# A change to a kernel

A Trainium2 kernel in Tile. Each change is traced through the code before it is run; then its result is given, and at the end why.

## The inputs

From the reference program:

~~~python
D_MODEL = 2048
BATCH = 1
SEQ = 512
DEPTH = 1
CHUNK = 64
PLE_DIM = 256
EPS = 1e-6
A_HEADS = 8
A_HEAD_DIM = 128
A_WIDTH = A_HEADS * A_HEAD_DIM
IDX_HEADS = 16
IDX_DIM = 64
TOPK_MAX = 256
R_HEADS = 8
R_KEY_DIM = 128
R_VAL_DIM = 128
R_WIDTH = R_HEADS * R_VAL_DIM
ROPE_BASE = 10000.0
N_BUCKETS = 32
MAX_DISTANCE = 128
SPLITS = (A_WIDTH, A_WIDTH, A_WIDTH, A_WIDTH,
          IDX_HEADS * IDX_DIM, IDX_DIM, IDX_HEADS,
          R_HEADS * R_KEY_DIM, R_HEADS * R_KEY_DIM,
          R_WIDTH, R_WIDTH,
          D_MODEL, D_MODEL)
IN_WIDTH = int(sum(SPLITS))
SPLIT_POINTS = tuple(int(s) for s in np.cumsum(SPLITS)[:-1])
kernel_name = 'hybrid_dsa_retention_gated_block'
_drawn_inputs = setup_inputs
def setup_inputs(seed: int = 0) -> dict:
    key = jax.random.key(seed)
    ks = jax.random.split(key, 14)
    f32 = jnp.float32
    x = jax.random.normal(ks[0], (BATCH, SEQ, D_MODEL), f32)
    p = jax.random.normal(ks[1], (DEPTH, BATCH, SEQ, PLE_DIM), f32)
    offsets = jax.random.randint(ks[2], (BATCH, 1), 0, 64) * CHUNK
    positions = (offsets + jnp.arange(SEQ)[None, :]).astype(jnp.int32)
    w_in = jax.random.normal(ks[3], (DEPTH, D_MODEL, IN_WIDTH), f32) * D_MODEL ** -0.5
    norm_gain = 1.0 + 0.02 * jax.random.normal(ks[4], (DEPTH, D_MODEL), f32)
    w_a_out = jax.random.normal(ks[5], (DEPTH, A_WIDTH, D_MODEL), f32) * A_WIDTH ** -0.5
    w_b_out = jax.random.normal(ks[6], (DEPTH, R_WIDTH, D_MODEL), f32) * R_WIDTH ** -0.5
    w_o = jax.random.normal(ks[7], (DEPTH, D_MODEL, D_MODEL), f32) * D_MODEL ** -0.5
    ret_gn_gain = 1.0 + 0.02 * jax.random.normal(ks[8], (DEPTH, R_WIDTH), f32)
    w_ple = jax.random.normal(ks[9], (DEPTH, PLE_DIM, D_MODEL), f32) * PLE_DIM ** -0.5
    w_ple_gate = jax.random.normal(ks[10], (DEPTH, D_MODEL, D_MODEL), f32) * D_MODEL ** -0.5
    rel_bias = 0.5 * jax.random.normal(ks[11], (N_BUCKETS, A_HEADS), f32)
    final_gain = 1.0 + 0.02 * jax.random.normal(ks[12], (D_MODEL,), f32)
    return {'x': x, 'p': p, 'positions': positions, 'w_in': w_in, 'norm_gain': norm_gain,
            'w_a_out': w_a_out, 'w_b_out': w_b_out, 'w_o': w_o, 'ret_gn_gain': ret_gn_gain,
            'w_ple': w_ple, 'w_ple_gate': w_ple_gate, 'rel_bias': rel_bias,
            'final_gain': final_gain}
def setup_inputs(seed=0):
    import zlib
    import numpy as np
    out = dict(_drawn_inputs(seed))
    spreads = {}
    factors = {'norm_gain': 4.383, 'ret_gn_gain': 8.0, 'rel_bias': 3.247, 'final_gain': 2.908}
    for name, (base, spread) in spreads.items():
        noise = np.random.default_rng([zlib.crc32(name.encode()), seed]).standard_normal(out[name].shape)
        drawn = base * np.exp(spread * noise) if base else spread * noise
        out[name] = __import__('jax').numpy.asarray(drawn.astype(out[name].dtype))
    for name, factor in factors.items():
        out[name] = (out[name] * factor).astype(out[name].dtype)
    return out
~~~

## The kernel

This version passes the check below. Parts that the changes do not touch are left out, as marked.

~~~python
import collections
import contextlib
import heapq
import math
import concourse.bass as bass
import concourse.tile as tile
from concourse import mybir
F32 = mybir.dt.float32
F32R = mybir.dt.float32r
BF = mybir.dt.bfloat16
I32 = mybir.dt.int32
AF = mybir.ActivationFunctionType
OP = mybir.AluOpType
L = 512
D = 2048
KT = D // 128
NH = 8
NT = L // 128
EPS = 1e-6
# ... lines 20 to 26 stand in the diff
PI_C = 0.00193500518798828125
PI_D = 2.0 * math.pi - PI_A - PI_B - PI_C
PI_CLAMP = 3.1415925
def block_kernel(tc, xT, pT, posb, posq, w_in, w_v, w_ik, w_a, w_b, w_o, w_ple, w_gate,
                 w_gt, w_pt, fgb, tab, gains, cst, dec, out, out_a, out_b):
    nc = tc.nc
    pe, dve, act, pool, sp = nc.tensor, nc.vector, nc.scalar, nc.gpsimd, nc.sync
    with contextlib.ExitStack() as ctx:
        cp = ctx.enter_context(tc.tile_pool(name="consts", bufs=1))
        up = ctx.enter_context(tc.tile_pool(name="slots", bufs=U_BUFS))
        bp = ctx.enter_context(tc.tile_pool(name="big", bufs=BIG_BUFS))
        wp = ctx.enter_context(tc.tile_pool(name="weights", bufs=W_BUFS))
        sm = ctx.enter_context(tc.tile_pool(name="small", bufs=8))
        pp = ctx.enter_context(tc.tile_pool(name="psum", bufs=8, space=bass.MemoryType.PSUM))
        dp = ctx.enter_context(tc.tile_pool(name="dram", bufs=1, space=bass.MemoryType.DRAM))
        if MANUAL:
            ctx.enter_context(tc.manual_schedule())
        def U(name, dt=F32):
            return up.tile([128, L], dt, name=name, tag="u")
        def B(name, dt=F32):
            return bp.tile([128, 1280], dt, name=name, tag="b")
        def P(name):
            return pp.tile([128, L], F32, name=name, tag="p")
        def S(name, n):
            return sm.tile([128, n], F32, name=name, tag=f"s{n}")
        def tok(t):
            return slice(128 * t, 128 * t + 128)
# ... lines 54 to 58 left out
        state = {"raw": 0, "split": 0, "rate": BG_RATE}
        in_raws = set()
        def raw(src, k0, nk, cols, plus=None):
            raws.append((src, k0, nk, cols, plus))
            return len(raws) - 1
        def block(src, chunks, cols=128):
            ids, k0 = [], 0
            for nk in chunks:
                ids.append(len(units))
                units.append((raw(src, k0, nk, cols), None, nk, cols))
                k0 += nk
            return ids
        def block_pair(s1, s2):
            b11, b12, b21, b22 = (s1, 0), (s2, 0), (s1, 8), (s2, 8)
            first = len(units)
            t = raw(*b12, 8, 128, b22)
            w11, w21, w22 = (raw(*b, 8, 128) for b in (b11, b21, b22))
            for r, plus in ((t, b11), (w11, b12), (w21, None), (w22, None), (t, w21), (t, None), (w11, None)):
                units.append((r, plus, 8, 128))
            return list(range(first, first + 7))
# ... lines 79 to 91 left out
                    t = wp.tile([128, 8, 128], F32, name="wraw", tag="wraw", bufs=RAW_BUFS)
# ... lines 93 to 111 left out
                    h, l = (view(wp.tile([128, 8, 128], F32R, name=n, tag=n), nk, cols) for n in ("wh", "wl"))
# ... lines 113 to 126 left out
        bg = collections.deque()
        soon = []
        tick = [0, 0]
        def later(n, f):
            if n <= 0:
                return f()
            tick[1] += 1
            heapq.heappush(soon, (tick[0] + n, tick[1], f))
# ... lines 135 to 148 left out
        def gemms(jobs, ahead=None, order=None, each=None):
            pss = [P(j[4]) for j in jobs]
# ... lines 151 to 173 left out
        PRODUCTS = ("s3", "a11", "a12", "s4", "s2", "a22", "s1")
        def gemm_pair(ids, X, done, late=False, each=None, e_raw=False):
# ... lines 176 to 207 left out
            for n, ks, end in runs:
# ... lines 209 to 213 left out
                for part in parts:
                    w, c = loaded[i][part], (ALL, LO)[part]
                    for k in ks:
                        pe.matmul(o[:, c], w[:, k], X[PRODUCTS[n]][k][:, c], start=(n < 4 and part == 0 and k == 0),
# ... lines 218 to 223 left out
                if end and each is not None:
                    each(n)
        def divide(t, src, sign):
            act.activation(t[:, LO], src, AF.Copy, scale=sign)
            if sign > 0:
                dve.tensor_sub(t[:, HI], src, t[:, LO].bitcast(F32))
            else:
                dve.scalar_tensor_tensor(t[:, HI], src, sign, t[:, LO].bitcast(F32), op0=OP.mult, op1=OP.subtract)
        def combos(lo, hi, name, keep=None):
            X = {n: [None] * 8 for n in PRODUCTS}
            T = {}
            def parts(n, k, src, sign=1.0):
                to = keep and keep(n, k)
                if to == "again":
                    return
                t = U(name + n, F32R)
                divide(t, src, sign)
                if to is None:
                    X[n][k] = t
                else:
                    later(6, lambda: sp.dma_start(to, t.bitcast(F32)))
            def sums(k):
                x, y = lo(k), hi(k)
                t1, t2 = T[k] = U("t1"), U("t2")
                dve.tensor_sub(t2[:, LO], x[:, LO], x[:, HI])
                dve.tensor_sub(t1[:, LO], x[:, HI], y[:, HI])
                dve.tensor_sub(t1[:, HI], x[:, LO], t1[:, LO])
                dve.tensor_sub(t2[:, HI], y[:, LO], t1[:, HI])
            def one(k, i):
                if i == 0:
                    parts("a11", k, lo(k)[:, LO], -1.0)
                    parts("a12", k, hi(k)[:, LO])
                elif i == 1:
                    sums(k)
                    parts("s3", k, T[k][1][:, LO])
                elif i == 2:
                    parts("s1", k, T[k][0][:, LO])
                    parts("s2", k, T[k][0][:, HI])
                else:
                    parts("s4", k, T.pop(k)[1][:, HI])
                    parts("a22", k, hi(k)[:, HI])
            return X, one
# ... lines 266 to 275 stand in the diff
            for n in (2 * h, 2 * h + 1):
                g, m = ((GB, 2 * n), (GA, 2 * n - 16))[n >= 8]
                u_g.append(block_pair(col(g, m), col(g, m + 1)))
        u_rz = [block_pair(col(RZ, m), col(RZ, m + 1)) for m in range(0, NH, 2)]
        u_qk = [block_pair(col(AQ, h), col(AK, h)) for h in range(NH)]
        u_az = [block_pair(col(AZ, h), col(AZ, h + 1)) for h in range(0, NH, 2)]
        u_wb = [block(w_b[m], (8,)) for m in range(16)]
        PAIRED = [m + 8 * i for m in range(8) for i in range(2)]
        u_wa = {m: block(w_a[m], (8,)) for m in PAIRED}
        u_d = [block_pair(w_o[m], w_o[m + 8]) for m in range(8)]
        u_p = [block(w_ple[:, 8 * q:8 * q + 8], (8,)) for q in range(MF // 4)]
        u_e = [block_pair(w_gate[m], w_gate[m + 1]) for m in range(0, MF, 2)]
        u_t = block(w_gt[0], (2,) * 3 + (1,) * 10, 512), block(w_pt[0], (1, 1), 512)
        in_raws.update(u_t[0][3:3 + IN_RAWS])
        g_sb = cp.tile([128, 40], F32, name="g_sb")
        sp.dma_start(g_sb, gains)
        ng, fg, gn = g_sb[:, 0:16], g_sb[:, 16:32], g_sb[:, 32:40]
        xs = []
        for k in range(KT):
            if k in (1, 2, 4, 8, 12):
                load_to(state["raw"] + 1)
            if k < 10:
                t = U("xk")
                sp.dma_start(t, xT[:, k, :])
                xs.append(t)
            elif k % 2 == 0:
                t = B("xk2")
                sp.dma_start(t[:, 0:1024].rearrange("p (a c) -> p a c", a=2), xT[:, k:k + 2, :])
                xs += [t[:, 0:512], t[:, 512:1024]]
        cs = cp.tile([128, 130], F32, name="cs")
        ident, invf, halfpi = cs[:, 0:128], cs[:, 128:129], cs[:, 129:130]
# ... lines 307 to 316 left out
        def rms_acc(src, k, c=ALL):
            i = k % 2
            if acc[i] is None:
                if i == 0 or acc_b[0] is None:
                    acc_b[0] = B("acc")
                acc[i] = acc_b[0][:, L * i:L * i + L]
# ... lines 323 to 385 left out
        R = {}
# ... lines 387 to 395 left out
            dve.tensor_mul(r2w, R["nat"], R["nat"])
# ... lines 397 to 408 left out
                dve.tensor_scalar(kn[:, c], ps[:, c], R["nat"][:, t:t + 1], None, op0=OP.mult)
# ... lines 410 to 438 left out
        def f_bcast():
            R["b"] = bcast(R["nat"], "r_b")[0]
        def f_pos():
            rel_i = U("rel_i", I32)
            pool.tensor_tensor(rel_i, pos_i, pos_i[:, 0:1].to_broadcast([128, L]), op=OP.subtract)
            dve.tensor_copy(relf, rel_i)
            pool.tensor_tensor(posq_i, posq_i, pos_i[:, 0:1].to_broadcast([128, 128]), op=OP.subtract)
            dve.tensor_copy(thr, posq_i)
            dve.tensor_scalar(thr, thr, tb[:, 64:65], None, op0=OP.add)
# ... lines 448 to 453 left out
        def f_rope1():
            ang = U("ang")
            dve.tensor_copy(ang, pos_i)
            dve.tensor_scalar(ang, ang, invf, None, op0=OP.mult)
            kk = U("kk")
            dve.tensor_scalar(kk, ang, TWO_PI_INV, ROUND, op0=OP.mult, op1=OP.add)
            dve.tensor_scalar(kk, kk, ROUND, None, op0=OP.subtract)
            R["ang"], R["kk"] = ang, kk
        def f_turns(i):
            ang = R["ang"]
            for c in (PI_A, PI_B, PI_C, PI_D)[2 * i:2 * i + 2]:
                dve.scalar_tensor_tensor(ang, R["kk"], -c, ang, op0=OP.mult, op1=OP.add)
            if i:
                dve.tensor_scalar(ang, ang, PI_CLAMP, -PI_CLAMP, op0=OP.min, op1=OP.max)
        def f_rope2():
            ang = R["ang"]
            st = U("st")
            act.activation(st, ang, AF.Sin)
            dve.scalar_tensor_tensor(ang, ang, -1.0, ang, op0=OP.mult, op1=OP.max)
            ct = U("ct")
            act.activation(ct, ang, AF.Sin, scale=-1.0, bias=halfpi)
            dve.tensor_scalar(st[0:64, :], st[0:64, :], -1.0, None, op0=OP.mult)
            R["ct"], R["st"] = ct, st
        N3 = [None] * 3
        todo.extend(N3 * 3 + [f_sum] + N3 * 3 + [f_rnat] + N3 * 3 + [f_bcast, None, f_keys1] + N3 * 3 + [f_keys2] + N3 * 2 + [f_keys3] + N3 * 2)
        later(80, f_pos)
        later(96, f_rope1)
        later(104, lambda: f_turns(0))
        later(112, lambda: f_turns(1))
        later(120, f_rope2)
        def index_score(n, lhsT, t):
            ikh, ikl = R["ik"]
            ln = 128 * (t + 1)
            ps = P("ps_is")
            q = lhsT[:, tok(t)]
            pe.matmul(ps[:, :ln], q, ikh[:, :ln], start=True, stop=False)
            pe.matmul(ps[:, :ln], q, ikl[:, :ln], start=False, stop=True)
            rl = U("relu")
# ... lines 492 to 498 stand in the diff
                dve.scalar_tensor_tensor(a, rl[:, :ln], wq[:, t, n:n + 1], a, op0=OP.mult, op1=OP.add)
        def index_tile(m, ix):
            todo.extend(N3)
# ... lines 502 to 535 stand in the diff
            ln = 128 * (t + 1)
            if i == 0:
                bias_e[b] = bp.tile([128, 2560], BF, name="mk", tag="b")
            q = 4 * gs[i // 4] + i % 4
            dve.tensor_scalar(bias_e[b][:, ln * i:ln * i + ln], relf[:, :ln], thr[:, q:q + 1], None, op0=OP.is_ge)
        def bias_mm(b):
            t, gs = b
            ln = 128 * (t + 1)
            mk = bias_e.pop(b)
            ps = P("ps_bias")
            for n in range(len(gs)):
                for i in range(3):
                    for j in range(4):
                        m = 4 * n + j
                        pe.matmul(ps[32 * j:32 * j + 32, ln * n:ln * n + ln], d3[:, i, :], mk[:, ln * m:ln * m + ln],
                                  start=(i == 0), stop=(i == 2), tile_position=(0, 32 * j))
            return ps
        def bias_out(b, ps):
            t, gs = b
            ln = 128 * (t + 1)
            e = U("bev")
            act.activation(e[:, :ln * len(gs)], ps[:, :ln * len(gs)], AF.Copy)
            for n, g in enumerate(gs):
                dst = bass.AP(tensor=scr.tensor, offset=scr.offset + 16 * (g % 8) * 1280 + TOFF[t],
                              ap=[[1280, 16], [128 * 1280, NH], [1, ln]])
                later(4 * n, lambda dst=dst, n=n: act.dma_start(dst, e[:, ln * n:ln * n + ln]))
# ... lines 562 to 594 stand in the diff
            later(lag, lambda: act.activation(h, src, AF.Copy))
            later(lag and lag + 1, lambda: dve.tensor_sub(l, src, h.bitcast(F32)))
            return h, l
        def three(o, lhs, rhs, cl, cr):
            pe.matmul(o, lhs[0][:, cl], rhs[0][:, cr], start=True, stop=False)
            pe.matmul(o, lhs[0][:, cl], rhs[1][:, cr], start=False, stop=False)
            pe.matmul(o, lhs[1][:, cl], rhs[0][:, cr], start=False, stop=True)
        def values(ids, name, each=lambda s: None):
            pss = [P("ps_vn") for _ in range(NT)]
            seq = ksteps(ids)
            for s, (i, k) in enumerate(seq):
                if k == 0:
                    split_to(i + AHEAD)
                    load_to(i + AHEAD + LOADS)
                h, l = loaded[i]
                a, b = hparts[s]
                for t in range(NT):
                    pe.matmul(pss[t], a[:, tok(t)], h[:, k], start=(s == 0), stop=False)
                    pe.matmul(pss[t], a[:, tok(t)], l[:, k], start=False, stop=False)
                    pe.matmul(pss[t], b[:, tok(t)], h[:, k], start=False, stop=(s == KT - 1))
                    step()
                each(s)
            return pss
        def normal(ps, name, t, dt=F32):
            v = U(name, dt)
# ... lines 620 to 626 stand in the diff
            g128 = (1.0 - 2.0 ** (-5.0 - h)) ** 128
            dect, rv = U("dect"), U("rvh")
            sp.dma_start(dect[:, 0:257], dec[:, h, :])
            sp.dma_start(rv.rearrange("p (t c) -> p t c", t=NT), rd[h // 4, :, :, hc].rearrange("t p c -> p t c"))
            ct, st = R["ct"], R["st"]
            E = {}
            def rotate(i, o):
                E[i] = o
                b = U("rb")
                act.activation(b[0:64, :], o[64:128, :], AF.Copy)
                act.activation(b[64:128, :], o[0:64, :], AF.Copy)
                later(3, lambda: dve.tensor_mul(o, o, ct))
                later(5, lambda: dve.tensor_mul(b, b, st))
                later(7, lambda: dve.tensor_add(o, o, b))
                if i:
                    for n, f in steps:
                        later(n, f)
# ... lines 644 to 648 left out
            def scores():
                ps = E["ps"] = P("ps_rs")
                for t in range(NT):
                    pe.matmul(ps[:, tok(t)], E[1][:, tok(t)], E[0][:, tok(t)], start=True, stop=True)
            def decay():
                at = E["at"] = U("at")
                dve.tensor_mul(at.rearrange("p (t q) -> p t q", t=NT), E["ps"].rearrange("p (t q) -> p t q", t=NT),
                               dect[:, None, 0:128].to_broadcast([128, NT, 128]))
            def turn(src, n):
                ps = P("ps_t")
                for t in range(n):
                    pe.transpose(ps[:, tok(t)], src[:, tok(t)], ident)
                return ps[:, 0:128 * n]
            def keys(i):
                if i == 0:
                    E["pk"] = turn(E[1], 3)
                else:
                    E["kn"] = U("kn")
                    act.activation(E["kn"][:, 0:384], E["pk"], AF.Copy, scale=dect[:, 256:257])
            def states(i):
                if i == 0:
                    ps = E["ps"] = P("ps_kv")
                    for t in range(3):
                        pe.matmul(ps[:, tok(t)], E["kn"][:, tok(t)], rv[:, tok(t)], start=True, stop=True)
                elif i == 1:
                    E["s"] = U("state")
                    act.activation(E["s"][:, 0:128], E["ps"][:, 0:128], AF.Copy)
                else:
                    for t in (1, 2):
                        dve.scalar_tensor_tensor(E["s"][:, tok(t)], E["s"][:, tok(t - 1)], g128, E["ps"][:, tok(t)],
                                                 op0=OP.mult, op1=OP.add)
            def values_out(t):
                if t == 0:
                    E["py"] = P("ps_y")
                    E["st"] = S("gst", 24)
                    E["mv"] = S("gmv", 8)
                o = E["py"][:, tok(t)]
                pe.matmul(o, E["at"][:, tok(t)], rv[:, tok(t)], start=True, stop=(t == 0))
                if t:
                    pe.matmul(o, E["qt"][:, tok(t - 1)], E["s"][:, tok(t - 1)], start=False, stop=True)
            def norm():
                st, mv, py = E["st"], E["mv"], E["py"]
                for t in range(NT):
                    dve.bn_stats(st[:, 6 * t:6 * t + 6], py[:, tok(t)])
                for t in range(NT):
                    dve.bn_aggr(mv[:, 2 * t:2 * t + 2], st[:, 6 * t:6 * t + 6])
                rs = S("grs", 4)
                dve.tensor_scalar(rs, mv.rearrange("p (t c) -> p t c", c=2)[:, :, 1], EPS, None, op0=OP.add)
                pool.tensor_tensor(rs, rs, mhalf[:, 0:NT], op=OP.pow)
                E["rs"] = rs
            def scale():
                mv, rs = E["mv"], E["rs"]
                yn = U("yn")
                for t in range(NT):
                    dve.tensor_scalar(yn[:, tok(t)], E["py"][:, tok(t)], mv[:, 2 * t:2 * t + 1], rs[:, t:t + 1],
                                      op0=OP.subtract, op1=OP.mult)
                E["yn"] = yn
            def back(i):
                if i == 0:
                    E["pt"] = turn(E["yn"], NT)
                else:
                    E["yT"] = U("yT")
                    act.activation(E["yT"], E["pt"], AF.Copy, scale=gn[:, h:h + 1])
                    later(2, lambda: sp.dma_start(yd[h], E["yT"]))
            steps = [(9, queries), (24, scores), (24, lambda: keys(0)), (28, decay), (29, lambda: keys(1))]
            steps += [(n, lambda i=i: states(i)) for i, n in enumerate((39, 41, 43))]
            steps += [(51, lambda t=t: values_out(t)) for t in range(NT)]
            steps += [(56, norm), (67, scale), (79, lambda: back(0)), (82, lambda: back(1))]
            return rotate
        x_wanted = collections.deque(x_at)
        def x_load(count):
            while x_wanted and count:
                n, k = x_wanted.popleft()
                Xh[n][k] = U("h" + n, F32R)
# ... lines 723 to 744 stand in the diff
            t = B("go")
            outs = [t[:, 0:512], t[:, 512:1024]]
            have = [0, 0]
            def done(c0, c1, i, q):
                o = outs[i]
                dve.tensor_add(o[:, q], c0, c1)
                have[i] += 1
                if have[i] == 2:
                    later(1, lambda: finish(i, o))
            gemm_pair(ids, Xh, done)
        def to(dst, func):
            def finish(i, o):
# ... lines 757 to 762 stand in the diff
                d, m = ((sgb, 2 * n), (sga, 2 * n - 16))[n >= 8]
# ... lines 764 to 777 stand in the diff
            def qk_out(i, o, h=h):
                if i == 0:
                    act.activation(o, o, AF.Copy, scale=128.0 ** -0.5)
# ... lines 781 to 789 stand in the diff
            def loads():
                for n, d in (("aq", qd), ("ak", kd)):
                    E[n] = U(n)
                    sp.dma_start(E[n], d[h])
                E["bm"] = B("bm")
                sp.dma_start(E["bm"], scr[h])
# ... lines 796 to 806 stand in the diff
                ln = 128 * (t + 1)
                ps = P("ps_l")
                if t:
                    three(ps[:, :ln], E["aqs"], E["aks"], tok(t), slice(0, ln))
                else:
                    pe.matmul(ps[:, :ln], E["aq"][:, tok(t)], E["ak"][:, 0:ln], start=True, stop=True)
                lg = E["bm"][:, TOFF[t]:TOFF[t] + ln]
                dve.tensor_tensor_reduce(out=lg, in0=ps[:, :ln], in1=lg, scale=1.0, scalar=-3e38,
                                         op0=OP.add, op1=OP.max, accum_out=mx[:, t:t + 1])
            def exps():
                nm = S("nm", 4)
                dve.tensor_scalar(nm, mx, -1.0, None, op0=OP.mult)
                for t in range(NT):
                    lg = E["bm"][:, TOFF[t]:TOFF[t] + 128 * (t + 1)]
                    act.activation(lg, lg, AF.Exp, bias=nm[:, t:t + 1], accum_out=sums[:, t:t + 1])
            def normalize():
                ri = S("ri", 4)
                dve.reciprocal(ri, sums)
                for t in range(NT):
                    lg = E["bm"][:, TOFF[t]:TOFF[t] + 128 * (t + 1)]
                    act.activation(lg, lg, AF.Copy, scale=ri[:, t:t + 1])
            def turn(i):
                ps = E["pt", i] = P("ps_pt")
                js = [(0, t) for t in range(4)] if i == 0 else [(1, 1), (1, 2), (1, 3), (3, 3)] if i == 1 \
                    else [(2, 2), (2, 3)]
                for n, (j, t) in enumerate(js):
                    pe.transpose(ps[:, tok(n)], E["bm"][:, TOFF[t] + 128 * j:TOFF[t] + 128 * j + 128], ident)
            def high(i):
                if i == 0:
                    E["p"] = B("pth", F32R), B("ptl", F32R)
                n = (512, 384, 256)[i]
                act.activation(E["p"][0][:, JOFF[i]:JOFF[i] + n], E["pt", i][:, 0:n], AF.Copy)
                if i == 1:
                    E["p3"] = U("p3")
                    act.activation(E["p3"][:, 0:128], E["pt", i][:, 384:512], AF.Copy)
            def low(i):
                n = (512, 384, 256)[i]
                c = slice(JOFF[i], JOFF[i] + n)
                dve.tensor_sub(E["p"][1][:, c], E["pt", i][:, 0:n], E["p"][0][:, c].bitcast(F32))
            seq = [(0, 0, 0)] + [(a, b, j) for j in range(1, NT - 1) for a, b in ((0, 0), (0, 1), (1, 0))] \
                + [(0, 0, 3), (0, 1, 0), (1, 0, 0)]
            def outs(n):
                if n == 0:
                    E["po"] = P("ps_o")
                po = E["po"]
# ... lines 852 to 860 stand in the diff
                    act.activation(E["oT"], po, AF.Copy)
            def gate(i):
                if i == 0:
                    E["z"] = U("z")
                    sp.dma_start(E["z"], zd[h])
                elif i == 1:
                    dve.tensor_mul(E["z"], E["z"], E["oT"])
                else:
                    aparts.append(split(E["z"], "a"))
            steps = [(-18, loads), (-8, mask), (-5, lambda: parts("aq")), (-4, lambda: parts("ak")), (4, values_load)]
            steps += [(n, lambda t=t: logits(t)) for t, n in enumerate((6, 7, 8, 9))]
            steps += [(10, exps), (13, normalize), (15, lambda: gate(0))]
            steps += [(19, lambda i=i: turn(i)) for i in range(3)]
            steps += [(n, lambda i=i: high(i)) for i, n in enumerate((20, 20, 21))]
            steps += [(n, lambda i=i: low(i)) for i, n in enumerate((21, 21, 22))]
            steps += [(n, lambda i=i: outs(i)) for i, n in enumerate((25, 25, 27, 27))]
# ... lines 877 to 879 left out
        def b_load(h):
            t = U("bk")
            sp.dma_start(t, bd[h])
            later(25, lambda: bparts.append(split(t, "b", 1)))
        for n in range(NH // 2):
            if n == NH // 2 - 1:
                while bg:
                    bg.popleft()()
                for h in range(NH):
                    later(4 + 3 * h, lambda h=h: b_load(h))
                heads = [attention_head(h) for h in range(NH)]
                later(38, heads[0].pop(0)[1])
            gate_pair(u_az[n], to(zd[2 * n:2 * n + 2], AF.Silu))
        gates = collections.deque()
        def gate_load(m):
            if m < 16:
                gates.append(U("sg"))
                sp.dma_start(gates[-1], sgb[m])
        gate_load(0)
        gate_load(1)
        for h in range(NH):
            for n, f in heads[h]:
                later(max(n + HEAD * h + 10, 0), f)
        def project_b(m):
            gate_load(m + 2)
            pw = gemm(u_wb[m], bparts, "ps_w")
            s = gates.popleft()
            dve.tensor_mul(s, pw, s)
            later(4, lambda: sp.dma_start(mbs[m], s))
# ... lines 909 to 911 left out
        Xm, x_step = combos(lambda k: merged[k], lambda k: merged[k + 8], "m")
# ... lines 913 to 1107 left out
        def a_out(m):
            e, b = (pool, F["ba"][0]) if m in (0, 3, 6, 9, 12) else (dve, F["ba"][1])
            e.tensor_mul(ys[m][:, A], ys[m][:, A], b[:, A])
            if m < Y_APART:
                sp.dma_start(out[:, m, A], ys[m][:, A])
            elif m % 2:
                t = ypair[m // 2][:, 0:2 * L].rearrange("p (a c) -> p a c", a=2)
                o = out[:, m - 1:m + 1, A] if m < MF else out_a[:, m - MF - 1:m - MF + 1, :]
                sp.dma_start(o, t[:, :, A])
        todo.extend([None] * 5 + [a_rms] + [None] * 3 + [a_bc])
        todo.extend([lambda m=m: (a_out(m), a_out(m + 1)) for m in range(0, 16, 2)])
        pg, pw = P("ps_tg"), P("ps_tw")
# ... lines 1120 to 1125 left out
        for i in range(2):
            c = slice(256 * i, 256 * i + 256)
# ... lines 1128 to 1131 left out
        for k in range(2):
            dve.scalar_tensor_tensor(e, r3[:, k:k + 1], 1.0 / D, e, op0=OP.mult, op1=OP.add)
        rl = cp.tile([128, 1], F32, name="rl")
        pool.tensor_tensor(rl, e, mhalf[:, 0:1], op=OP.pow)
        dve.tensor_mul(s, s, fgn)
        bb = [P("ps_b3") for _ in range(2)]
        for b in bb:
            pe.matmul(b[:, 0:128], rl.to_broadcast([128, 128]), ident, start=True, stop=True)
        act.activation(s, s, AF.Copy, scale=rl)
        sp.dma_start(out_b, s)
        b3 = U("b3")
        act.activation(b3[:, 0:128], bb[0][:, 0:128], AF.Copy)
        for q in range(MF // 4):
            o = U("yo")
            for i in range(4):
                m = 4 * q + i
                if i == 3:
                    pool.tensor_mul(o[:, tok(i)], ys[m][:, C3], b3[:, 0:128])
                else:
                    dve.tensor_mul(o[:, tok(i)], ys[m][:, C3], bb[1][:, 0:128])
            sp.dma_start(out[:, 4 * q:4 * q + 4, C3], o.rearrange("p (a c) -> p a c", a=4))
MF = 12
U_BUFS = 70
BIG_BUFS = 5
W_BUFS = 3
RAW_BUFS = 7
R_KEPT = 5
R_GAPS = {"a11": 0, "a12": 0, "a22": 12}
R_BACK = 16
R_BACK_AT = [9 + 7 * j for j in range(6)] + [62, 66]
Y_APART = 8
IN_RAWS = 2
# ... lines 1164 to 1172 stand in the diff
THR = [None, -90, -63, -45, -31, -22, -15, -11, -7, -6, -5, -4, -3, -2, -1, 0,
       1, 2, 3, 4, 5, 6, 7, 8, 12, 16, 23, 32, 46, 64, 91]
ROW = [15, 14, 13, 12, 11, 10, 9, 8, 7, 6, 5, 4, 3, 2, 1, 0,
       17, 18, 19, 20, 21, 22, 23, 24, 25, 26, 27, 28, 29, 30, 31]
def _layout(x, p, positions, w_in, norm_gain, w_a_out, w_b_out, w_o, ret_gn_gain,
            w_ple, w_ple_gate, rel_bias, final_gain):
    import numpy as np
    f32 = np.float32
    def tiles(w, c=128):
        k, n = w.shape
        return np.ascontiguousarray(w.reshape(k // 128, 128, n // c, c).transpose(2, 1, 0, 3))
    def chans(v):
        return v.reshape(-1, 128).T
    w = np.asarray(w_in)[0]
    o = {}
    o["xT"] = np.ascontiguousarray(np.asarray(x)[0].T.reshape(KT, 128, L).transpose(1, 0, 2))
    o["pT"] = np.ascontiguousarray(np.asarray(p)[0, 0].T.reshape(2, 128, L).transpose(1, 0, 2))
    pos = np.asarray(positions)[0]
# ... lines 1191 to 1198 stand in the diff
    o["w_b"] = tiles(np.asarray(w_b_out)[0])
    o["w_o"] = tiles(np.asarray(w_o)[0])
    o["w_ple"] = np.ascontiguousarray(
        np.asarray(w_ple)[0].reshape(2, 128, 16, 128).transpose(1, 2, 0, 3).reshape(128, 32, 128))
    o["w_gate"] = tiles(np.asarray(w_ple_gate)[0])
    o["w_gt"] = tiles(np.asarray(w_ple_gate)[0][:, 1536:], 512)
    o["w_pt"] = tiles(np.asarray(w_ple)[0][:, 1536:], 512)
    o["fgb"] = np.ascontiguousarray(np.broadcast_to(np.asarray(final_gain)[None, 1536:], (128, 512)))
    tab = np.asarray(rel_bias)
    t = np.zeros((128, 65), f32)
# ... lines 1209 to 1215 left out
    o["gains"] = np.ascontiguousarray(np.concatenate(
        [chans(np.asarray(norm_gain)[0]), chans(np.asarray(final_gain)), chans(np.asarray(ret_gn_gain)[0])], axis=1))
    c = np.zeros((128, 130), f32)
    c[:, :128] = np.eye(128)
    c[:, 128] = np.tile((10000.0 ** (-np.arange(64) / 64.0)).astype(f32), 2)
    c[:, 129] = math.pi / 2
    o["cst"] = c
    s = np.arange(128)[:, None]
    q = np.arange(128)[None, :]
    dec = np.zeros((128, NH, 257))
    for h in range(NH):
        g = math.log(1.0 - 2.0 ** (-5.0 - h))
        dec[:, h, :128] = np.where(q // 64 >= s // 64, np.exp(g * np.abs(q - s)), 0.0) * 128.0 ** -0.5
        dec[:, h, 128:256] = np.exp(g * (q + 1.0))
        dec[:, h, 256] = np.exp(g * (127.0 - s[:, 0])) * 128.0 ** -0.5
    o["dec"] = dec.astype(f32)
    return o
OUTS = {"y": (128, MF, L), "ya": (128, 16 - MF, 384), "yb": (128, 512)}
def _assemble(y, ya, yb):
    import numpy as np
    def rows(t):
        return t.transpose(2, 1, 0).reshape(t.shape[2], -1)
    last = np.concatenate([rows(ya), yb])
    return np.concatenate([rows(y), last], axis=1)[None]
def kernel(**inputs):
    import numpy as np
# ... lines 1242 to 1245 left out
    args = [nc.dram_tensor(n, a.shape, mybir.dt.from_np(a.dtype), kind="ExternalInput").ap()
            for n, a in arrays.items()]
    for n, shape in OUTS.items():
        args.append(nc.dram_tensor(n, shape, F32, kind="ExternalOutput").ap())
# ... lines 1250 to 1252 left out
    return _assemble(*(np.asarray(r.results[0][n]) for n in OUTS))
~~~

## The check

Each version is built for the chip and then run in the instruction-level simulator with its race detector on. The run must end, and the outputs must be finite and agree with the reference within bounds. A version can fail by a data race, a semaphore race, a deadlock, NaN or inf, wrong values, a read of memory that it has not written, or a refusal by the build. The simulator fills memory that was never written with NaN and refuses most reads of bytes that still belong to an earlier tile. Tile gives a tile its slot at its first write; tiles of one tag take their slots in the order in which the code first writes them, while other ready work may be reordered; a deadlock over slots is found when the kernel is built.

## Change 1, to the kernel above

~~~diff
--- before.py
+++ after.py
@@ -20,7 +20,6 @@
 NEG = -1e30
 TOFF = [0, 128, 384, 768]
 JOFF = [0, 512, 1024]
-IOFF = [0, 0, 256, 640]
 TWO_PI_INV = 1.0 / (2.0 * math.pi)
 ROUND = 12582912.0
 PI_A, PI_B = 6.25, 0.03125
@@ -266,10 +265,11 @@
         X_STEPS = 4
         K8 = (8, 8)
         col = lambda g, m: w_in[g + m]
-        AQ, AK, AZ, IQ, RQ, RK, RZ, GA, GB = 0, 8, 16, 24, 32, 40, 48, 56, 72
+        AQ, AK, AZ, IQ, RQ, RK, RZ, GA, GB, AV = 0, 8, 16, 24, 32, 40, 48, 56, 72, 88
         u_ik = block(w_ik, (2, 2, 4, 4, 4), 208)
         u_iq = [None] + [block(col(IQ, m), K8) for m in range(1, 8)]
-        u_rv, u_av = ([block(w_v[i], (2,) * 8, 512) for i in g] for g in ((0, 1), (2, 3)))
+        u_rv = [block(w_v[i], (2,) * 8, 512) for i in range(2)]
+        u_av = [block_pair(col(AV, h), col(AV, h + 1)) for h in range(0, NH, 2)]
         u_r, u_g = [], []
         for h in range(NH):
             u_r.append(block_pair(col(RQ, h), col(RK, h)))
@@ -492,7 +492,7 @@
             act.activation(rl[:, :ln], ps[:, :ln], AF.Relu)
             if n == 0 and t == 1:
                 R["isc"] = B("isc")
-            a = R["isc"][:, IOFF[t]:IOFF[t] + ln]
+            a = R["isc"][:, TOFF[t]:TOFF[t] + ln]
             if n == 0:
                 dve.tensor_scalar(a, rl[:, :ln], wq[:, t, n:n + 1], None, op0=OP.mult)
             else:
@@ -502,34 +502,50 @@
             for s in range(2):
                 for t in range(1, NT):
                     todo.append(lambda s=s, t=t: index_score(2 * m + s, ix[s], t))
+        AWAY = PRODUCTS[X_STAY:]
+        hd = dp.tile([K_AWAY * len(AWAY), 128, L], F32, name="hd")
+        x_at = {(n, k): hd[K_AWAY * i + k] for i, n in enumerate(AWAY) for k in range(K_AWAY)}
+        xn = {}
+        def xn_load(k):
+            for i in (k, k + 8):
+                xn[i] = U("xn")
+                sp.dma_start(xn[i], xT[:, i, :])
+        def xn_norm(k):
+            for i in (k, k + 8):
+                dve.scalar_tensor_tensor(xn[i], xn[i], ng[:, i:i + 1], R["b"], op0=OP.mult, op1=OP.mult)
+        Xh, h_step = combos(lambda k: xn[k], lambda k: xn[k + 8], "h", lambda n, k: x_at.get((n, k)))
+        def x_build(k):
+            if k < 7:
+                bg.append(lambda: xn_load(k + 1))
+            bg.append(lambda: xn_norm(k))
+            bg.extend([lambda i=i: h_step(k, i) for i in range(X_STEPS)])
         index_tile(0, ix)
         for m in range(1, 8):
+            if m == X_FROM:
+                bg.append(lambda: xn_load(0))
+                for k in range(X_EARLY):
+                    x_build(k)
             ix = iq_split(gemm(u_iq[m], hparts, "ps_iq", slice(128, L)))
             index_tile(m, ix)
         def f_masks():
-            R["mneg"] = bp.tile([128, 2560], BF, name="mneg", tag="b")
-            mneg = R["mneg"]
             for t in range(1, NT):
-                o = IOFF[t] + 128 * t + 64
+                o = TOFF[t] + 128 * t + 64
                 dve.memset(R["isc"][0:64, o:o + 64], -3.2e38)
-            dve.memset(mneg[:, 0:128], 0.0)
-            dve.memset(mneg[0:64, 64:128], NEG)
+            dve.memset(R["isc"][:, 0:128], 0.0)
+            dve.memset(R["isc"][0:64, 64:128], NEG)
         todo.append(f_masks)
         state["rate"] = BG_RATES[0]
         def topk_round(t, last):
-            a = R["isc"][:, IOFF[t]:IOFF[t] + 128 * (t + 1)]
+            a = R["isc"][:, TOFF[t]:TOFF[t] + 128 * (t + 1)]
             m8 = S("m8", 8)
             dve.max(m8, a)
             dve.match_replace(out=a, in_to_replace=m8, in_values=a, imm_value=-3.39e38)
             if last:
-                dve.tensor_scalar(R["mneg"][:, TOFF[t]:TOFF[t] + 128 * (t + 1)], a, -3.3e38, NEG,
-                                  op0=OP.is_gt, op1=OP.mult)
+                dve.tensor_scalar(a, a, -3.3e38, NEG, op0=OP.is_gt, op1=OP.mult)
         scr = dp.tile([NH, 128, 1280], F32, name="scr")
         mnd = dp.tile([128, 1280], F32, name="mnd")
         def mask_store():
-            t = B("mf")
-            dve.tensor_copy(t, R["mneg"][:, 0:1280])
-            later(20, lambda: sp.dma_start(mnd, t))
+            later(20, lambda: sp.dma_start(mnd, R.pop("isc")))
         bias_e = {}
         def bias_mask(b, i):
             t, gs = b
@@ -562,33 +578,26 @@
         def bias_banks(banks):
             for b, ps in [(b, bias_mm(b)) for b in banks]:
                 bias_out(b, ps)
-        AWAY = PRODUCTS[X_STAY:]
-        hd = dp.tile([8 * len(AWAY), 128, L], F32, name="hd")
-        x_at = {(n, k): hd[8 * i + k] for i, n in enumerate(AWAY) for k in range(8)}
-        xn = {}
-        def xn_load(k):
-            for i in (k, k + 8):
-                xn[i] = U("xn")
-                sp.dma_start(xn[i], xT[:, i, :])
-        def xn_norm(k):
-            for i in (k, k + 8):
-                dve.scalar_tensor_tensor(xn[i], xn[i], ng[:, i:i + 1], R["b"], op0=OP.mult, op1=OP.mult)
-        Xh, h_step = combos(lambda k: xn[k], lambda k: xn[k + 8], "h", lambda n, k: x_at.get((n, k)))
-        bg.append(lambda: xn_load(0))
-        for k in range(8):
-            if k < 7:
-                bg.append(lambda k=k: xn_load(k + 1))
-            bg.append(lambda k=k: xn_norm(k))
-            bg.extend([lambda k=k, i=i: h_step(k, i) for i in range(X_STEPS)])
-        for r in range(16):
-            for t in range(1, NT):
-                bg.append(lambda r=r, t=t: topk_round(t, r == 15))
-        bg.append(mask_store)
         banks = [(t, tuple(range(8 * t + g, 8 * t + g + n))) for t, n in enumerate((4, 2, 1, 1)) for g in range(0, 8, n)]
+        for k in range(X_EARLY, 8):
+            x_build(k)
+        rounds = collections.deque(lambda r=r, t=t: topk_round(t, r == 15) for r in range(16) for t in range(1, NT))
+        rounds.append(mask_store)
+        behind = collections.deque()
+        def aside(f):
+            if len(behind) % 4 == 0 and rounds:
+                behind.append(rounds.popleft())
+            behind.append(f)
+        for _ in range(ROUNDS_FIRST):
+            behind.append(rounds.popleft())
+        behind.extend([lambda: None] * (-len(behind) % 4))
         for n in range(0, len(banks), 2):
             two = banks[n:n + 2]
-            bg.extend([lambda b=b, i=i: bias_mask(b, i) for b in two for i in range(4 * len(b[1]))])
-            bg.append(lambda two=two: later(6, lambda: bias_banks(two)))
+            for b in two:
+                for i in range(4 * len(b[1])):
+                    aside(lambda b=b, i=i: bias_mask(b, i))
+            aside(lambda two=two: later(6, lambda: bias_banks(two)))
+        behind.extend(rounds)
         def split(src, name, lag=0):
             h = U(name + "h", F32R)
             l = U(name + "l", F32R)
@@ -620,7 +629,7 @@
             act.activation(v, ps, AF.Copy, scale=R["nat"][:, t:t + 1])
             return v
         yd, bd, zd, qd, kd = (dp.tile([NH, 128, L], F32, name=n) for n in ("yd", "bd", "zd", "qd", "kd"))
-        vd = dp.tile([2, 7, 128, L], F32, name="vd")
+        vd = dp.tile([NH, 128, L + 384], F32, name="vd")
         rd = dp.tile([2, NT, 128, L], F32, name="rd")
         def retention(h):
             hc = slice(128 * (h % 4), 128 * (h % 4) + 128)
@@ -723,22 +732,13 @@
                 sp.dma_start(Xh[n][k].bitcast(F32), x_at[n, k])
                 count -= 1
         for i in range(2):
-            for t, ps in enumerate(values(u_rv[i], "rv")):
+            each = (lambda s: x_load(X_RATES[s])) if i else (lambda s: None)
+            for t, ps in enumerate(values(u_rv[i], "rv", each)):
                 act.dma_start(rd[i, t], normal(ps, "rv", t))
-        for i in range(2):
-            if i:
-                state["rate"] = BG_RATE
-            pss = values(u_av[i], "av", lambda s, i=i: x_load(X_RATES[i][s % 2]))
-            vs = [normal(ps, "av", t, F32 if t == NT - 1 else F32R) for t, ps in enumerate(pss)]
-            for t in range(NT - 1):
-                vl = U("avl", F32R)
-                dve.scalar_tensor_tensor(vl, pss[t], R["nat"][:, t:t + 1], vs[2 * t].bitcast(F32), op0=OP.mult,
-                                         op1=OP.subtract)
-                vs.insert(2 * t + 1, vl)
-            for j, v in enumerate(vs):
-                later(8 + 2 * j, lambda v=v, j=j, i=i: act.dma_start(vd[i, j], v if j == 6 else v.bitcast(F32)))
         for i in range(len(x_wanted)):
             later(1 + 3 * i, lambda: x_load(1))
+        assert not bg
+        bg.extend(behind)
         state["rate"] = BG_RATES[1]
         sgb, sga, mbs = (dp.tile([16, 128, L], F32, name=n) for n in ("sgb", "sga", "mbs"))
         def gate_pair(ids, finish):
@@ -757,6 +757,18 @@
                 act.activation(o, o, func)
                 act.dma_start(dst[i], o)
             return finish
+        def values_turn(h, o):
+            ps = P("ps_vt")
+            for t in range(NT):
+                pe.transpose(ps[:, tok(t)], o[:, tok(t)], ident)
+            v, l = U("av", F32R), U("avl", F32R)
+            act.activation(v[:, 0:384], ps[:, 0:384], AF.Copy)
+            act.activation(v[:, 384:].bitcast(F32), ps[:, 384:], AF.Copy)
+            later(2, lambda: dve.tensor_sub(l[:, 0:384], ps[:, 0:384], v[:, 0:384].bitcast(F32)))
+            later(4, lambda: sp.dma_start(vd[h, :, 0:L], v.bitcast(F32)))
+            later(7, lambda: sp.dma_start(vd[h, :, L:], l[:, 0:384].bitcast(F32)))
+        for n, u in enumerate(u_av):
+            gate_pair(u, lambda i, o, n=n: later(4, lambda: values_turn(2 * n + i, o)))
         for h in range(NH):
             gate_pair(u_r[h], retention(h))
             for n in (2 * h, 2 * h + 1):
@@ -764,14 +776,14 @@
                 gate_pair(u_g[n], to(d[m:m + 2], AF.Sigmoid))
         state["rate"] = BG_RATES[2]
         for n, u in enumerate(u_rz):
-            y = B("y2")
+            y = U("y"), U("y")
             def b_out(i, o, y=y, n=n):
                 act.activation(o, o, AF.Silu)
-                pool.tensor_mul(o, o, y[:, L * i:L * i + L])
+                pool.tensor_mul(o, o, y[i])
                 pool.dma_start(out=bd[2 * n + i], in_=o)
             def y_load(y=y, n=n):
                 for i in range(2):
-                    sp.dma_start(y[:, L * i:L * i + L], yd[2 * n + i])
+                    sp.dma_start(y[i], yd[2 * n + i])
             later(16 if n else 0, y_load)
             gate_pair(u, b_out)
         for h in range(NH):
@@ -781,9 +793,7 @@
                 act.dma_start((qd, kd)[i][h], o)
             gate_pair(u_qk[h], qk_out)
         aparts = []
-        av = []
         def attention_head(h):
-            hc = slice(128 * (h % 4), 128 * (h % 4) + 128)
             E = {}
             mx = S("mx", 4)
             sums = S("sums", 4)
@@ -796,11 +806,9 @@
             def mask():
                 pool.dma_start(out=E["bm"], in_=mnd, accum_op=OP.add)
             def values_load():
-                if h % 4 == 0:
-                    av[:] = [U("av", F32R) for _ in range(6)] + [U("av3")]
-                    for i, t in enumerate(av):
-                        sp.dma_start(t.bitcast(F32) if i < 6 else t, vd[h // 4, i])
-                E["v"] = av[0:6:2], av[1:6:2], av[6]
+                E["v"] = U("av", F32R), U("avl", F32R)
+                sp.dma_start(E["v"][0].bitcast(F32), vd[h, :, 0:L])
+                sp.dma_start(E["v"][1][:, 0:384].bitcast(F32), vd[h, :, L:])
             def parts(n):
                 E[n + "s"] = split(E[n], n)
             def logits(t):
@@ -852,9 +860,9 @@
                 for i in range(3 * n, min(3 * n + 3, len(seq))):
                     a, b, j = seq[i]
                     if j == NT - 1:
-                        pe.matmul(po[:, 384:], E["v"][2][:, hc], E["p3"][:, 0:128], start=False, stop=False)
+                        pe.matmul(po[:, 384:], E["v"][0][:, tok(3)].bitcast(F32), E["p3"][:, 0:128], start=False, stop=False)
                     else:
-                        pe.matmul(po[:, 128 * j:], E["v"][a][j][:, hc], E["p"][b][:, JOFF[j]:JOFF[j] + L - 128 * j],
+                        pe.matmul(po[:, 128 * j:], E["v"][a][:, tok(j)], E["p"][b][:, JOFF[j]:JOFF[j] + L - 128 * j],
                                   start=(i == 0), stop=(i == len(seq) - 1))
                 if n == 3:
                     E["oT"] = U("oT")
@@ -1164,9 +1172,12 @@
 AHEAD = 3
 LOADS = 5
 BG_RATE = 4
-BG_RATES = (2, 20, 9)
+BG_RATES = (2, 13, 13)
 X_STAY = 3
-X_RATES = (1, 0), (1, 2)
+K_AWAY = 4
+X_FROM, X_EARLY = 4, 2
+X_RATES = (0,) * 8 + (1,) * 4 + (2,) * 4
+ROUNDS_FIRST = 12
 HEAD = 13
 WARM = 10
 MANUAL = True
@@ -1191,8 +1202,8 @@
     o["posb"] = np.ascontiguousarray(np.broadcast_to(pos[None, :], (128, L)))
     o["posq"] = np.ascontiguousarray(np.repeat(pos.reshape(128, 4).T, 32, axis=0))
     o["w_in"] = np.concatenate([tiles(w[:, a:b]) for a, b in
-                                ((0, 2048), (3072, 5120), (5200, 7248), (8272, 13392))])
-    o["w_v"] = np.concatenate([tiles(w[:, a:a + 1024], 512) for a in (7248, 2048)])
+                                ((0, 2048), (3072, 5120), (5200, 7248), (8272, 13392), (2048, 3072))])
+    o["w_v"] = tiles(w[:, 7248:8272], 512)
     o["w_ik"] = np.ascontiguousarray(
         np.concatenate([w[:, 5120:5200], w[:, 4096:4224]], axis=1).reshape(KT, 128, 208).transpose(1, 0, 2))
     o["w_a"] = tiles(np.asarray(w_a_out)[0])
~~~

### Trace

1. The diff, in order.
   - `IOFF` goes; scores move to `TOFF` offsets in `isc`.
   - `AV = 88`. `u_av` becomes four `block_pair`s, and `u_rv` keeps `w_v[0]` and `w_v[1]`.
   - `AWAY`, `hd`, `x_at`, `xn_*` and `Xh` move up. `K_AWAY` limits the spill, and `x_build` queues builds from `m == X_FROM`.
   - `mneg` and `mf` go; the mask is made in `isc` (tag "b") and stored to `mnd`.
   - `behind` interleaves top-k rounds with bias masks.
   - `vd` becomes `[8,128,896]`. The av `values` calls go, and `values_turn` adds `ps_vt`, `av` and `avl`.
   - `y2` (tag "b") becomes two `U("y")`.
   - `values_load` reads `vd[h]`, and `outs` takes `tok(j)`.
   - Constants change, and `_layout` reorders `w_in` and `w_v`.

2. Do the score regions overlap? `TOFF = [0,128,384,768]` with lengths 128, 256, 384, 512 gives 0:128, 128:384, 384:768, 768:1280. They are disjoint and fill the 1280 columns. `R["isc"] = B("isc")` happens at n=0, t=1, the first tile, before any slice. `f_masks` writes 0:128 by memset, so every byte sent to `mnd` has a writer. The masked corner for t=1 is o = 128+128+64 = 320, columns 320:384, the last 64 of the diagonal block. This closes.

3. Does the in-place mask keep its meaning? Picked entries hold -3.39e38; `is_gt -3.3e38` gives 0, times NEG gives 0. Unpicked and -3.2e38 entries give 1, times NEG gives -1e30. The `t=0` block is 0.0 with NEG in rows 0:64, columns 64:128, as `mneg` had. Input and output are the same aligned range, with no partial overlap. The dtype is F32 throughout, so `dma_start(mnd, ...)` casts nothing on its SP queue; the Trainium skill's DMA page ties casts to the GpSimd queue.

4. Do all rounds precede the store? There are 16*3 = 48 rounds, and `mask_store` is the 49th entry. Twelve go first; 12 % 4 is 0, so no padding is added. Banks number 2+4+8+8 = 22, with 32 masks per t, 128 in all, plus 11 `bias_banks` entries: 139 asides. One deque entry goes before every three asides, so 46 or so places are offered to the 37 left. All are taken, in order, with `mask_store` last. `R.pop("isc")` runs 20 ticks later, once.

5. Can the attention read `mnd` before it is stored? `while bg: bg.popleft()()` drains before the last `gate_pair(u_az[3], ...)`. That pair covers seven products of eight k, so 20 ticks should pass inside it. Head 0's `mask` is registered after it, at -8+10 = 2 ticks. The Tile dependency on `mnd` then orders it.

6. Could the drain pile up `mk` tiles in five "b" slots? There are 12+37+139 = 188 entries. Pairs before the drain number 4+24+4+8+3 = 43; at 56 steps and one entry per 13 steps that is about 185. The step rule is left out; on this count, a few entries of the last bank pair remain, and those need only two `mk` tiles. `isc` has been released by then or is one further slot. No cycle is shown.

7. Are the weights in place? Blocks: 16 (0:2048), 16 (3072:5120), 16 (5200:7248), 40 (8272:13392) make 88, then 8 for 2048:3072. So `AV = 88` reaches the av columns, with heads 0 to 7 at 88 to 95. `w_v` now has two 512-wide blocks, exactly `range(2)`.

8. Is the norm factor lost with `normal` removed for av? `Xh` is built from `xn`, multiplied by `ng` and `R["b"]`, as for the `u_qk` pairs. The products arrive normalized.

9. `values_turn`: `o` is channels by tokens. Each `pe.transpose` writes 128 columns of one bank, four in all, giving tokens on partitions. These transposes do not accumulate, so flag clearing in the bank harms nothing; the Trainium skill's PSUM page describes four packed transposes as fine. `v[:, 0:384]` is rounded to F32R, `v[:, 384:]` is kept F32, and `l[:, 0:384]` gets the remainder two ticks later. ACT and DVE both read PSUM; GpSimd does not. Stores fill `vd[h]` 0:512 and 512:896, in full.

10. Does the reader touch unwritten `avl` columns? The load fills `[:, 0:384]`, and `seq` takes a=1 only with j in 0..2. The j=3 entry is caught first and uses `E["v"][0][:, tok(3)].bitcast(F32)` with F32 `p3`. Operand dtypes match. Head 7's `vd` store happens long before attention.

11. Spill indices: `AWAY` is s4, s2, a22, s1. `hd` holds 16 tiles, and `4*i + k` runs 0 to 15. Loads: `X_RATES` has 16 entries, 4*1 + 4*2 = 12 loads, and four more at ticks 1, 4, 7, 10. Those four are s1, last in `PRODUCTS`. The run order in `gemm_pair` is left out.

12. Does a load precede its store? The first load is at s=8 of the second `values`, 64+32 = 96 steps in. At rate 2 that is about 48 entries, past k=3, whose stores follow by six ticks. The order holds.

13. Does `assert not bg` hold? Entries are 1+7+8+32 = 48, thirteen of them queued at m=4. The remaining 35 need 70 steps of the 128 in two `values` calls. It holds on the printed counts.

14. U slots: `Xh` now keeps 24+16 = 40 tiles before reloading. If `hparts` is 32 U tiles and all 40 of `Xh` were built by then, with `ct`, `st` and two `xn`, the peak near the start of the second `values` would be above 70 while `hparts` frees two per s. A first write waiting on later matmuls could then close a cycle. Where `hparts` is allocated and when `step` pops `bg` are left out, so this stays open. After `values`, 56 tiles plus `ct`, `st`, `y`, `av`, `avl` leave rotating room.

15. `R["b"]` at m=4: `f_bcast` stands about fifty entries into `todo` after the first `gemms`, and three 16-step `gemm`s precede m=4, so it runs in the first steps of m=4. The first `xn_norm` follows later still.

16. Weighing: layout, mask values, weight blocks, transposed values and load order all close. The riskiest new access is the `avl` load of 384 columns, closed because `seq` takes a=1 only with j in 0..2. The open risk is U pressure ending in a slot deadlock, which the printed lines do not establish. The forecast is a pass.

Verdict before the run: it passes the check (chance of passing: 64 in 100).

### Result

The version passed the check.

## Why change 1 passed

A near version deadlocked:

~~~text
DeadlockException: Deadlock detected!
Tile go_8258 (needed by I-8343, InstTensorTensor from kernel.py::756) is waiting for a slot of tag 'b' of pool 'big' (bufs=5); all of that tag's slots are held by isc_854, mk_7961, mk_8217, mneg_1494, y2_8255.
Tile wh_8414 (needed by I-8416, InstActivation from kernel.py::113) is waiting for a slot of tag 'wh' (without tag= or offset=, a tile's tag is its name) of pool 'weights' (bufs=3); all of that tag's slots are held by wh_8344, wh_8367, wh_8389.
[cut]
~~~

From that version to this one (the hunks that bear on the fault; 2 others are left out):

~~~diff
--- before.py
+++ after.py
@@ -530,27 +529,22 @@
             index_tile(m, ix)
         def f_masks():
-            R["mneg"] = bp.tile([128, 2560], BF, name="mneg", tag="b")
-            mneg = R["mneg"]
             for t in range(1, NT):
-                o = IOFF[t] + 128 * t + 64
+                o = TOFF[t] + 128 * t + 64
                 dve.memset(R["isc"][0:64, o:o + 64], -3.2e38)
-            dve.memset(mneg[:, 0:128], 0.0)
-            dve.memset(mneg[0:64, 64:128], NEG)
+            dve.memset(R["isc"][:, 0:128], 0.0)
+            dve.memset(R["isc"][0:64, 64:128], NEG)
         todo.append(f_masks)
         state["rate"] = BG_RATES[0]
         def topk_round(t, last):
-            a = R["isc"][:, IOFF[t]:IOFF[t] + 128 * (t + 1)]
+            a = R["isc"][:, TOFF[t]:TOFF[t] + 128 * (t + 1)]
             m8 = S("m8", 8)
             dve.max(m8, a)
             dve.match_replace(out=a, in_to_replace=m8, in_values=a, imm_value=-3.39e38)
             if last:
-                dve.tensor_scalar(R["mneg"][:, TOFF[t]:TOFF[t] + 128 * (t + 1)], a, -3.3e38, NEG,
-                                  op0=OP.is_gt, op1=OP.mult)
+                dve.tensor_scalar(a, a, -3.3e38, NEG, op0=OP.is_gt, op1=OP.mult)
         scr = dp.tile([NH, 128, 1280], F32, name="scr")
         mnd = dp.tile([128, 1280], F32, name="mnd")
         def mask_store():
-            t = B("mf")
-            dve.tensor_copy(t, R["mneg"][:, 0:1280])
-            later(20, lambda: sp.dma_start(mnd, t))
+            later(20, lambda: sp.dma_start(mnd, R.pop("isc")))
         bias_e = {}
         def bias_mask(b, i):
@@ -783,12 +777,12 @@
         state["rate"] = BG_RATES[2]
         for n, u in enumerate(u_rz):
-            y = B("y2")
+            y = U("y"), U("y")
             def b_out(i, o, y=y, n=n):
                 act.activation(o, o, AF.Silu)
-                pool.tensor_mul(o, o, y[:, L * i:L * i + L])
+                pool.tensor_mul(o, o, y[i])
                 pool.dma_start(out=bd[2 * n + i], in_=o)
             def y_load(y=y, n=n):
                 for i in range(2):
-                    sp.dma_start(y[:, L * i:L * i + L], yd[2 * n + i])
+                    sp.dma_start(y[i], yd[2 * n + i])
             later(16 if n else 0, y_load)
             gate_pair(u, b_out)
~~~

The place most likely to break was tag "b", with `BIG_BUFS = 5`. The change spreads top-k rounds and bias masks through `behind`, into the retention and gate pairs, so the score tile now lives while one `gate_pair` after another writes its `t = B("go")`.

In the near version the message lists the five holders: `isc_854`, `mneg_1494`, `mk_7961`, `mk_8217`, `y2_8255`. `go_8258` then has no slot. `isc` is held from early on until the last top-k round, and `mneg` until `mask_store`; two `mk` tiles belong to a bank pair; `y2` stays until the gate's `finish` multiplies by it, and that comes after `go`. The same gate's `dve.tensor_add` in `done` cannot run without `go`, and the message shows `wh_8414` stuck behind three held `wh` slots, so likely the tensor queue could not reach the matmuls that would free the `mk` tiles.

The passing version removes two holders. The mask is formed in place by `dve.tensor_scalar(a, a, -3.3e38, NEG, ...)`, so `mneg` and the `mf` copy vanish, and `y = U("y"), U("y")` moves to tag "u". That leaves `isc`, two `mk` and `go`, four of five slots. The deciding rule, that a tag's tiles share `bufs` slots and a first write waits for a free one, is shown by the message.

On a chip. No chip run of this version is shown, and a pass in the simulator leaves that open.

The trace in hindsight. The forecast was right, but no step counted tag "b" during the `u_rz` gates, which is the real risk. Step 1 noted that `mneg`, `mf` and `y2` leave the tag; step 6 looked at "b" only for the final drain and left out `go`. Steps 2 and 3 correctly closed the in-place mask.

Step 4 is loose, not wrong, in "46 or so places". The 12 opening rounds add none, and 139 asides at one round per three offer 47 places; 37 are indeed left, so its conclusion stands.

Step 6 rested on the left-out step rule, step 14 on the unseen allocation of `hparts`, and steps 12 and 13 on the assumed popping rate. Step 12's 96 steps are four too few: `each(s)` runs after the four `step()` calls of s=8, so the first load comes 64+36 = 100 steps in, which only helps the order. The pass settles the build's slot doubts in 6 and 14 and the assert in 13.

To carry over. When a change stretches a tile's life into later loops, list every tile of its tag alive at each later first write, including the loop's own output, and compare with `bufs`.
